# Transformer blocks with several attention kinds over 256 tokens

A Trainium2 kernel in Tile, and a series of changes to it. Each change is traced through the code, then its result is given.

The 256 rows are split into two streams of 128, written as Python generators that `tile_blocks` advances in turn, stream 1 some steps behind stream 0. Stream 0 loads each weight block by DMA, splits it into a `whi` and a `wlo` tile, and multiplies with three matmuls per k-tile into PSUM; stream 1 pops the same pair from `made` and reads it later. The pairs live in `wring` (8 slots per tag) and, while `self.W.extra` is set, every third pair lives in `wringx` (4 slots per tag). Most head work, normalisation and gating runs as side generators, with transposes and matmuls on TensorE and the rest on ScalarE, VectorE and GpSimd, and shares two `mm` and two `tr` banks with the main generators. Dependencies follow from the order in which the code writes and reads tiles, and a slot passes on only after all accesses to its tile.

## The inputs

The reference program's inputs, by name, type and shape:

~~~text
x: float32 [1, 256, 1024]
norm1_w: float32 [1, 1024]
w_in: float32 [1, 1024, 6656]
q_norm_w: float32 [1, 64]
k_norm_w: float32 [1, 64]
w_ret_out: float32 [1, 1024, 1024]
w_moba_out: float32 [1, 512, 1024]
w_o: float32 [1, 1024, 1024]
norm2_w: float32 [1, 1024]
w_ffn_gate: float32 [1, 1024, 2816]
w_ffn_up: float32 [1, 1024, 2816]
w_ffn_down: float32 [1, 2816, 1024]
p_2: float32 [2, 1, 256, 256]
ffn1_w_in_2: float32 [2, 1024, 5632]
ffn1_w_out_2: float32 [2, 2816, 1024]
ffn2_w_in_2: float32 [2, 1024, 5632]
ffn2_w_out_2: float32 [2, 2816, 1024]
ln_g_2: float32 [2, 4, 1024]
ln_b_2: float32 [2, 4, 1024]
ple_w_gate_2: float32 [2, 1024, 1024]
ple_b_gate_2: float32 [2, 1024]
ple_w_proj_2: float32 [2, 256, 1024]
fox_w_in_2: float32 [1, 1024, 3088]
fox_b_f_2: float32 [1, 16]
fox_w_o_2: float32 [1, 1024, 1024]
mla_w_dq_2: float32 [1, 1024, 384]
mla_q_norm_2: float32 [1, 384]
mla_w_uq_2: float32 [1, 384, 16, 192]
mla_w_o_2: float32 [1, 2048, 1024]
kv_w_down_2: float32 [1024, 320]
kv_norm_2: float32 [256]
kv_w_up_2: float32 [256, 16, 256]
~~~

## The kernel

This version passes the check below.

~~~python
import math
from contextlib import ExitStack
import numpy as np
import concourse.bass as bass
import concourse.tile as tile
from concourse import bacc, mybir
from concourse._compat import with_exitstack
F32 = mybir.dt.float32
F32R = mybir.dt.float32r
BF16 = mybir.dt.bfloat16
AF = mybir.ActivationFunctionType
ALU = mybir.AluOpType
AX = mybir.AxisListType
PSUM = bass.MemoryType.PSUM
P = 128
D = 1024
S = 256
HID = 2816
NCH = HID // 256
ALPHA = (2 * 2) ** 0.25
NEG = -1e30
LAG = 5
LAG_EXTRA = 5
RMS_LAG = 3
RAMP = 4
WARM = 0
W_BUFS = 8
RAW_BUFS = 3
W_EXTRA = 4
RAW_EXTRA = 2
class Weights:
    def __init__(self, nc, flat, raw, ring):
        self.nc, self.flat, self.raw, self.ring = nc, flat, raw, ring
        self.layout = {k: [] for k in flat}
        self.offset = {k: 0 for k in flat}
        self.made, self.count = {}, [0, 0]
        self.extra = None
    def get(self, t, key, kts, c0, n):
        i = self.count[t]
        self.count[t] += 1
        if t == 1:
            what, hi, lo = self.made.pop(i)
            assert what == (key, tuple(kts), c0, n)
            return hi, lo
        nc, w = self.nc, len(kts) * n
        assert w <= 1024
        off = self.offset[key]
        self.offset[key] = off + P * w
        self.layout[key].append((tuple(kts), c0, n))
        rawp, ring = self.raw, self.ring
        if self.extra is not None:
            rawp = self.extra[0] if i % (RAW_BUFS + RAW_EXTRA) < RAW_EXTRA else rawp
            ring = self.extra[1] if i % (W_BUFS + W_EXTRA) * W_EXTRA % (W_BUFS + W_EXTRA) < W_EXTRA else ring
        raw = rawp.tile([P, 1024], F32, tag="raw", name=f"raw{i}")
        hi = ring.tile([P, 1024], F32R, tag="whi", name=f"whi{i}")
        lo = ring.tile([P, 1024], F32R, tag="wlo", name=f"wlo{i}")
        nc.sync.dma_start(raw[:, :w], self.flat[key][off : off + P * w].rearrange("(p c) -> p c", p=P))
        nc.scalar.copy(hi[:, :w], raw[:, :w])
        for c in (slice(0, w // 2), slice(w // 2, w)):
            nc.vector.tensor_sub(lo[:, c], raw[:, c], hi[:, c].bitcast(F32))
        hi3 = hi[:, :w].rearrange("p (k n) -> p k n", k=len(kts))
        lo3 = lo[:, :w].rearrange("p (k n) -> p k n", k=len(kts))
        self.made[i] = ((key, tuple(kts), c0, n), hi3, lo3)
        return hi3, lo3
class Program:
    def __init__(self, ctx, tc, io, flat):
        self.tc, self.nc, self.io = tc, tc.nc, io
        pool = lambda name, bufs, **k: ctx.enter_context(tc.tile_pool(name=name, bufs=bufs, **k))
        self.const = pool("const", 1)
        self.resid = pool("resid", 1)
        self.xtp = pool("xtp", 4)
        self.tp = pool("tp", 6)
        self.gbp = pool("gbp", 3)
        self.work = pool("work", 5)
        self.small = pool("small", 8)
        self.mmp = pool("mmp", 2, space=PSUM)
        self.trp = pool("trp", 2, space=PSUM)
        self.accp = pool("accp", 2, space=PSUM)
        self.W = Weights(tc.nc, flat, pool("raw", RAW_BUFS), pool("wring", W_BUFS))
        self.bcache = {}
        self.sh = {}
        self.n = 0
        self.main = [self.run(0), self.run(1)]
        self.sides = [[], []]
        self.narrow = False
        self.after = None
        self.stage = self.extra = None
    def constants(self):
        nc, io = self.nc, self.io
        self.ident = self.const.tile([P, P], F32, name="ident")
        nc.sync.dma_start(self.ident, io["ident"])
        warm = self.work.tile([P, 1024], BF16, tag="w", name="warm")[:, :512]
        nc.vector.memset(warm, 0.0)
        bank = self.tr_bank()
        for _ in range(WARM):
            nc.tensor.matmul(bank, warm[:, :P], warm, start=True, stop=True)
        self.normw = self.const.tile([P, 2, 8], F32, name="normw")
        nc.sync.dma_start(self.normw, io["norm_w"])
        self.mhalf = self.const.tile([P, 8], F32, name="mhalf")
        nc.vector.memset(self.mhalf, -0.5)
    def mask_constants(self):
        nc, io = self.nc, self.io
        self.identb = self.const.tile([P, P], BF16, name="identb")
        nc.vector.tensor_copy(self.identb, self.ident)
        self.maskb = self.const.tile([P, 512], BF16, name="maskb")
        mf = self.wt("mf")
        nc.sync.dma_start(mf, io["mask"])
        nc.vector.tensor_copy(self.maskb, mf)
    def step(self, t):
        try:
            next(self.main[t])
        except StopIteration:
            return False
        for g in list(self.sides[t]):
            self.advance(t, g)
        return True
    def lag(self):
        return min(1 + self.W.count[0] // RAMP, LAG if self.W.extra is None else LAG_EXTRA)
    def advance(self, t, g):
        try:
            next(g)
        except StopIteration:
            self.sides[t].remove(g)
    def spawn(self, t, g):
        self.sides[t].append(g)
        self.advance(t, g)
        return g
    def join(self, t, g):
        while g in self.sides[t]:
            yield
    def idle(self, n):
        for _ in range(n):
            yield
    def open_stage(self, **pools):
        if self.extra is not None:
            self.extra.close()
            self.extra = self.W.extra = None
        self.stage = self.stage or ExitStack()
        enter = lambda name, bufs: self.stage.enter_context(self.tc.tile_pool(name=name, bufs=bufs, side="right"))
        return [enter(name, bufs) for name, bufs in pools.items()]
    def close_stage(self):
        self.stage.close()
        self.stage = None
        self.open_extra()
    def open_extra(self):
        self.extra = ExitStack()
        enter = lambda name, bufs: self.extra.enter_context(self.tc.tile_pool(name=name, bufs=bufs))
        self.W.extra = [enter("rawx", RAW_EXTRA), enter("wringx", W_EXTRA)]
    def wt(self, name, pool=None, tag="w", w=512, **k):
        self.n += 1
        return (pool or self.work).tile([P, w], F32, tag=tag, name=f"{name}{self.n}", **k)
    def sm(self, name, shape):
        self.n += 1
        return self.small.tile([P] + list(shape), F32, tag="s%d" % int(np.prod(shape)), name=f"{name}{self.n}")
    def mm_bank(self):
        self.n += 1
        return self.mmp.tile([P, 512], F32, tag="mm", name=f"mm{self.n}")
    def tr_bank(self):
        self.n += 1
        return self.trp.tile([P, 512], F32, tag="tr", name=f"tr{self.n}")
    def acc_bank(self, t):
        self.n += 1
        return self.accp.tile([P, 512], F32, tag=f"acc{t}", name=f"acc{self.n}")
    def bcast(self, t, name, ap, w=D):
        if t == 0:
            g = self.gbp.tile([P, D], F32, tag="gb", name=f"gb_{name}")[:, :w]
            if self.after is not None:
                self.nc.gpsimd.tensor_copy(g[:, :1], self.after)
            self.nc.scalar.dma_start(g, ap.partition_broadcast(P))
            self.bcache[name] = g
            return g
        return self.bcache.pop(name)
    def rsqrt(self, v, n, scale, eps):
        u = self.sm("u", [n])
        self.nc.vector.tensor_scalar(u, v, scale, eps, op0=ALU.mult, op1=ALU.add)
        r = self.sm("rs", [n])
        self.nc.gpsimd.tensor_tensor(r, u, self.mhalf[:, :n], op=ALU.pow)
        return r
    def pair(self, t, nk, kind="T"):
        self.n += 1
        pool = self.xtp if kind == "X" else self.tp
        return tuple(
            pool.tile([P, 4, P], F32R, tag=f"{kind}{t}", name=f"{kind}{w}{t}_{self.n}")[:, :nk] for w in ("hi", "lo")
        )
    def split(self, dst, ps, nk):
        ps3 = ps[:, : nk * P].rearrange("p (k n) -> p k n", k=nk)
        hi, lo = dst
        self.nc.scalar.copy(hi, ps3)
        self.nc.vector.tensor_sub(lo, ps3, hi.bitcast(F32))
        return dst
    def to_tr(self, src, nk):
        tr = self.tr_bank()
        for k in range(nk):
            self.nc.tensor.transpose(tr[:, k * P : (k + 1) * P], src[:, k * P : (k + 1) * P], self.ident)
        return tr
    def transpose_split(self, t, src, nk, kind="T"):
        return self.split(self.pair(t, nk, kind), self.to_tr(src, nk), nk)
    def gemm(self, t, out, xT, xks, key, kts, c0, n, start, stop):
        whi, wlo = self.W.get(t, key, kts, c0, n)
        for j, k in enumerate(xks):
            xhi, xlo = xT[k // 4]
            a = xhi[:, k % 4, :]
            b = xlo[:, k % 4, :]
            s, e = start and j == 0, stop and j == len(xks) - 1
            self.nc.tensor.matmul(out, a, whi[:, j, :], start=s, stop=False)
            self.nc.tensor.matmul(out, a, wlo[:, j, :], start=False, stop=False)
            self.nc.tensor.matmul(out, b, whi[:, j, :], start=False, stop=e)
    def full(self, t, out, xT, nk, key, c0, n, step=2):
        for k0 in range(0, nk, step):
            ks = list(range(k0, min(nk, k0 + step)))
            self.gemm(t, out, xT, ks, key, ks, c0, n, k0 == 0, ks[-1] == nk - 1)
            yield
    def partial(self, t, accs, xT, nk, key, k0, first, last):
        for n in range(2):
            if accs[n] is None:
                accs[n] = self.acc_bank(t)
            for q in range(0, nk, 2):
                self.gemm(t, accs[n], xT, [q, q + 1], key, [k0 + q, k0 + q + 1], n * 512, 512,
                          first and q == 0, last and q == nk - 2)
                yield
    def rms(self, t, x):
        ss = self.sm("ss", [2])
        for n, c in enumerate(self.halves(x)):
            self.nc.scalar.activation(self.wt("sq"), c, AF.Square, accum_out=ss[:, n : n + 1])
        s1 = self.sm("s1", [1])
        self.nc.vector.tensor_add(s1, ss[:, 0:1], ss[:, 1:2])
        return self.rsqrt(s1, 1, 1.0 / D, 1e-6)
    def scaled_T(self, t, x, w):
        out = []
        for n, c in enumerate(self.halves(x)):
            tr = self.to_tr(c, 4)
            hi, lo = self.pair(t, 4, "X")
            for k in range(4):
                ps, wk = tr[:, k * P : (k + 1) * P], w[:, 4 * n + k : 4 * n + k + 1]
                self.nc.scalar.activation(hi[:, k, :], ps, AF.Copy, scale=wk)
                self.nc.vector.scalar_tensor_tensor(
                    lo[:, k, :], ps, wk, hi[:, k, :].bitcast(F32), op0=ALU.mult, op1=ALU.subtract
                )
            out.append((hi, lo))
        return out
    def x_T(self, t, halves):
        return [self.transpose_split(t, h, 4, "X") for h in halves]
    def halves(self, x):
        return [x[:, n * 512 : (n + 1) * 512] for n in range(2)]
    def layer_norm(self, t, x, i, j, accs=None, alpha=1.0, eps=1e-5, final=False, ss=None):
        nc = self.nc
        g = self.bcast(t, f"g{i}{j}", self.io["ln_g"][i, j])
        b = self.bcast(t, f"b{i}{j}", self.io["ln_b"][i, j])
        if accs is not None:
            ss = self.sm("ss", [2])
            for n, c in enumerate(self.halves(x)):
                nc.vector.scalar_tensor_tensor(
                    c, c, alpha, accs[n], op0=ALU.mult, op1=ALU.add, accum_out=ss[:, n : n + 1]
                )
        nm = self.sm("nm", [1])
        nc.vector.tensor_scalar(nm, ss[:, 0:1], ss[:, 1:2], -1.0 / D, op0=ALU.add, op1=ALU.mult)
        vs = self.sm("vs", [2])
        for n, c in enumerate(self.halves(x)):
            nc.scalar.activation(self.wt("sq"), c, AF.Square, bias=nm, accum_out=vs[:, n : n + 1])
        yield
        v = self.sm("v", [1])
        nc.vector.tensor_add(v, vs[:, 0:1], vs[:, 1:2])
        rs = self.rsqrt(v, 1, 1.0 / D, eps)
        for n in range(2):
            c = slice(n * 512, (n + 1) * 512)
            nc.vector.scalar_tensor_tensor(x[:, c], x[:, c], nm, g[:, c], op0=ALU.add, op1=ALU.mult)
            if n == 0:
                yield
            nc.vector.scalar_tensor_tensor(x[:, c], x[:, c], rs, b[:, c], op0=ALU.mult, op1=ALU.add)
            if final:
                nc.scalar.dma_start(self.io["out"][t * P : (t + 1) * P, c], x[:, c])
            yield
    def row_rms(self, c, w, g):
        nc = self.nc
        sq = self.wt("sq")
        ss = self.sm("ss", [1])
        nc.scalar.activation(sq[:, :w], c[:, :w], AF.Square, accum_out=ss)
        rs = self.rsqrt(ss, 1, 1.0 / w, 1e-6)
        n = self.wt("n")
        nc.vector.scalar_tensor_tensor(n[:, :w], c[:, :w], rs, g, op0=ALU.mult, op1=ALU.mult)
        return n
    def ffn_hidden(self, t, ps, rs, out):
        nc = self.nc
        s = self.wt("sl")[:, :256]
        h = self.wt("hs", tag="hs", w=256, bufs=2)
        if rs is None:
            nc.scalar.activation(s, ps[:, 0:256], AF.Silu)
            nc.vector.tensor_mul(h, ps[:, 256:512], s)
        else:
            nc.scalar.activation(s, ps[:, 0:256], AF.Silu, scale=rs)
            nc.vector.scalar_tensor_tensor(h, ps[:, 256:512], rs, s, op0=ALU.mult, op1=ALU.mult)
        yield
        out.append(self.transpose_split(t, h, 2))
    def ffn(self, t, xT, gu, down, rs=None, last_extra=None):
        accs = [None, None]
        prev = None
        for c in range(NCH + 1):
            if t == 0 and c == last_extra:
                self.W.extra = None
            if c < NCH:
                ps = self.mm_bank()
                yield from self.full(t, ps, xT, 8, gu, c * 512, 512)
                hT = []
                new = (self.spawn(t, self.ffn_hidden(t, ps, rs, hT)), hT)
            if prev is not None:
                yield from self.join(t, prev[0])
                yield from self.partial(t, accs, prev[1], 2, down, 2 * (c - 1), c == 1, c == NCH)
            prev = new
        return accs
    def softmax_T(self, t, banks, scores, pT):
        nc, sp = self.nc, self.sp
        nk = P * (t + 1)
        pt = {}
        for heads in banks:
            hb = len(heads)
            w = hb * nk
            ps = self.tr_bank()
            ps3 = ps[:, :w].rearrange("p (h k) -> p h k", h=hb)
            for j, h in enumerate(heads):
                scores(h, ps[:, j * nk : (j + 1) * nk], j == 0)
            nc.tensor.matmul(
                ps3[:, :, t * P :], self.identb, self.maskb[:, : hb * P].rearrange("p (h k) -> p h k", h=hb),
                start=False, stop=True,
            )
            nm = self.sm("nm", [hb])
            nc.vector.tensor_reduce(nm, ps3, axis=AX.X, op=ALU.max, negate=True)
            pr = self.wt("pr", sp, f"pr{t}", 256 if self.narrow and t == 0 else 512)
            pr3 = pr[:, :w].rearrange("p (h k) -> p h k", h=hb)
            su = self.sm("su", [hb])
            for j in range(hb):
                nc.scalar.activation(pr3[:, j, :], ps3[:, j, :], AF.Exp, bias=nm[:, j : j + 1], accum_out=su[:, j : j + 1])
            rc = self.sm("rc", [hb])
            nc.vector.reciprocal(rc, su)
            nc.vector.tensor_mul(pr3, pr3, rc.unsqueeze(2).to_broadcast([P, hb, nk]))
            for j, h in enumerate(heads):
                pt[h] = pr3[:, j, :]
            yield
        for kb in range(t + 1):
            tr = self.tr_bank()
            for h in range(4):
                nc.tensor.transpose(tr[:, h * P : (h + 1) * P], pt[h][:, kb * P : (kb + 1) * P], self.ident)
            s = self.wt("pT", sp, "pT", bufs=3)
            nc.scalar.copy(s, tr)
            pT.append(s.rearrange("p (h q) -> p h q", h=4))
            yield
    def pv64(self, t, pT, vs, v0):
        po = self.tr_bank()
        for h in range(4):
            r0 = 64 * (h % 2)
            o = po[r0 : r0 + 64, (h // 2) * P : (h // 2 + 1) * P]
            for kb in range(t + 1):
                self.nc.tensor.matmul(
                    o, vs[kb][:, v0 + h * 64 : v0 + (h + 1) * 64], pT[kb][:, h, :], start=kb == 0, stop=kb == t
                )
        return po
    def first_block(self, t, x):
        nc, io, sh = self.nc, self.io, self.sh
        hT = self.scaled_T(t, x, self.normw[:, 0, :])
        rs = self.rms(t, x)
        if t == 0:
            self.sp, sc = self.open_stage(b1=2, b1c=1)
        sp = self.sp
        ps = self.mm_bank()
        yield from self.full(t, ps, hT, 8, "w_in", 0, 512)
        if t == 0:
            self.mask_constants()
            self.qkw = sc.tile([P, 2], F32, name="qkw")
            nc.sync.dma_start(self.qkw, io["qk_norm"])
            nc.vector.tensor_scalar_mul(self.qkw[:, 0:1], self.qkw[:, 0:1], 0.125)
            self.rot = []
            for u in range(2):
                r = sc.tile([P, 2, P], F32, name=f"rot{u}")
                nc.sync.dma_start(r, io["rot_ret"][u])
                self.rot.append(r)
            self.dm = sc.tile([P, 4, 2, P], F32, name="dm")
            nc.sync.dma_start(self.dm, io["decay"])
        mv = self.wt(f"mv{t}", sp, f"mv{t}", bufs=1)
        nc.scalar.activation(mv, ps, AF.Copy, scale=rs)
        sh["mv", t] = mv
        mobaT = self.pair(t, 4)
        sides = []
        for g in range(2):
            ps = self.mm_bank()
            yield from self.full(t, ps, hT, 8, "w_in", 512 + g * 512, 512)
            sides.append(self.spawn(t, self.moba_heads(t, g, ps, rs, mobaT)))
        accs = [None, None]
        late = None
        for g in range(2):
            base = 1536 + g * 1536
            ps = self.mm_bank()
            yield from self.full(t, ps, hT, 8, "w_in", base, 512)
            rv = self.wt("rv", sp, "rv", bufs=3)
            nc.scalar.activation(rv, ps, AF.Copy, scale=rs)
            sh["rv", t, g] = rv
            ps = self.mm_bank()
            yield from self.full(t, ps, hT, 8, "w_in", base + 512, 512)
            o = self.wt("ro", sp, "ro", bufs=2)
            ret = self.spawn(t, self.ret_heads(t, g, ps, rs, o))
            if late is not None:
                yield from self.join(t, late[0])
                yield from self.partial(t, accs, late[1], 4, "w_ret", 0, True, False)
            ps = self.mm_bank()
            yield from self.full(t, ps, hT, 8, "w_in", base + 1024, 512)
            retT = []
            late = (self.spawn(t, self.ret_gate(t, ps, rs, o, ret, retT)), retT)
        mT, mixes = [], []
        for n in range(2):
            ps = self.mm_bank()
            yield from self.full(t, ps, hT, 8, "w_in", 4608 + n * 1024, 512)
            sg = self.wt("sga", sp, f"pr{t}")
            nc.scalar.activation(sg, ps, AF.Sigmoid, scale=rs)
            ps = self.mm_bank()
            yield from self.full(t, ps, hT, 8, "w_in", 5120 + n * 1024, 512)
            sb = self.wt("sgb", sp, f"pr{t}")
            nc.scalar.activation(sb, ps, AF.Sigmoid, scale=rs)
            if n == 0:
                yield from self.join(t, late[0])
                yield from self.partial(t, accs, late[1], 4, "w_ret", 4, False, True)
                for g in sides:
                    yield from self.join(t, g)
            nc.vector.tensor_mul(sg, accs[n], sg)
            ps = self.mm_bank()
            yield from self.full(t, ps, [mobaT], 4, "w_moba", n * 512, 512)
            mixes.append(self.spawn(t, self.mix(t, ps, sg, sb, mT)))
        accs = [None, None]
        for kk in range(2):
            yield from self.join(t, mixes[kk])
            yield from self.partial(t, accs, [mT[kk]], 4, "w_o", 4 * kk, kk == 0, kk == 1)
        for n in range(2):
            c = slice(n * 512, (n + 1) * 512)
            nc.vector.tensor_add(x[:, c], x[:, c], accs[n])
        rs = self.rms(t, x)
        if t == 0:
            self.after = self.const.tile([P, 1], F32, name="after")
            nc.gpsimd.tensor_copy(self.after, rs)
        yield from self.idle(RMS_LAG)
        hT = self.scaled_T(t, x, self.normw[:, 1, :])
        if t == 1:
            self.close_stage()
        accs = yield from self.ffn(t, hT, "ffn_gu", "ffn_down", rs)
        for n in range(2):
            c = slice(n * 512, (n + 1) * 512)
            nc.vector.tensor_add(x[:, c], x[:, c], accs[n])
        yield from self.idle(3)
        return self.x_T(t, self.halves(x))
    def mix(self, t, ps, sg, sb, mT):
        nc = self.nc
        nc.vector.tensor_mul(sb, ps, sb)
        nc.vector.tensor_add(sg, sg, sb)
        yield
        mT.append(self.transpose_split(t, sg, 4))
    def moba_heads(self, t, g, ps, rs, mobaT):
        nc, sh, sp = self.nc, self.sh, self.sp
        qk = self.wt("qk", sp, "qk")
        nc.scalar.activation(qk, ps, AF.Copy, scale=rs)
        qk3 = qk.rearrange("p (h d) -> p h d", h=8)
        sq = self.wt("sq")
        nc.scalar.activation(sq, qk, AF.Square)
        ss = self.sm("ss", [8])
        nc.vector.tensor_reduce(ss, sq.rearrange("p (h d) -> p h d", h=8), axis=AX.X, op=ALU.add)
        rs = self.rsqrt(ss, 8, 1.0 / 64, 1e-6)
        nc.vector.tensor_mul(qk3, qk3, rs.unsqueeze(2).to_broadcast([P, 8, 64]))
        yield
        yield
        tr3 = self.to_tr(qk, 4).rearrange("p (k n) -> p k n", k=4)
        qT = sp.tile([P, 2, P], F32, tag="qT", bufs=3, name=f"mqT{t}{g}")
        if t == 0:
            sh["mk", g] = sp.tile([P, 2, S], F32, tag="kT", bufs=3, name=f"mkT{g}")
        kT = sh["mk", g]
        nc.scalar.activation(qT, tr3[:, 0:2, :], AF.Copy, scale=self.qkw[:, 0:1])
        nc.scalar.activation(kT[:, :, t * P : (t + 1) * P], tr3[:, 2:4, :], AF.Copy, scale=self.qkw[:, 1:2])
        yield
        def scores(h, out, first):
            r = slice(64 * (h % 2), 64 * (h % 2) + 64)
            nc.tensor.matmul(out, qT[r, h // 2, :], kT[r, h // 2, : P * (t + 1)], start=first, stop=False)
        pT = []
        yield from self.softmax_T(t, ((0, 2), (1, 3)), scores, pT)
        po = self.pv64(t, pT, [sh["mv", u] for u in range(t + 1)], g * 256)
        self.split([m[:, 2 * g : 2 * g + 2, :] for m in mobaT], po, 2)
    def rotate(self, dst, src, table, half, nv):
        nc = self.nc
        w = 2 * half
        s4 = src.rearrange("p (v s h) -> p v s h", v=nv, s=2)
        tmp = self.wt("rt")[:, : nv * w]
        t4 = tmp.rearrange("p (v s h) -> p v s h", v=nv, s=2)
        nc.vector.tensor_mul(
            dst.rearrange("p (v w) -> p v w", v=nv),
            src.rearrange("p (v w) -> p v w", v=nv),
            table[:, 0, :].unsqueeze(1).to_broadcast([P, nv, w]),
        )
        for s in range(2):
            nc.vector.tensor_mul(
                t4[:, :, s, :],
                s4[:, :, 1 - s, :],
                table[:, 1, s * half : (s + 1) * half].unsqueeze(1).to_broadcast([P, nv, half]),
            )
        nc.vector.tensor_add(dst, dst, tmp)
    def ret_heads(self, t, g, ps, rs, o):
        nc, sh, sp = self.nc, self.sh, self.sp
        qk = self.wt("rqk", sp, "qk")
        raw = self.wt("rqr")
        nc.scalar.activation(raw, ps, AF.Copy, scale=rs)
        self.rotate(qk, raw, self.rot[t], 64, 4)
        yield
        tr3 = self.to_tr(qk, 4).rearrange("p (k n) -> p k n", k=4)
        qT = sp.tile([P, 2, P], F32, tag="qT", bufs=3, name=f"rqT{t}{g}")
        if t == 0:
            sh["rk", g] = sp.tile([P, 2, S], F32, tag="kT", bufs=3, name=f"rkT{g}")
        kT = sh["rk", g]
        nc.scalar.copy(qT, tr3[:, 0:2, :])
        nc.scalar.copy(kT[:, :, t * P : (t + 1) * P], tr3[:, 2:4, :])
        yield
        pss = self.tr_bank()
        w = 256 * (t + 1)
        ps4 = pss[:, :w].rearrange("p (h b n) -> p h b n", h=2, b=t + 1)
        for h in range(2):
            for b in range(t + 1):
                nc.tensor.matmul(ps4[:, h, b, :], kT[:, h, b * P : (b + 1) * P], qT[:, h, :], start=True, stop=True)
        s = self.wt("rs", sp, "pT", bufs=3)
        s4 = s[:, :w].rearrange("p (h b n) -> p h b n", h=2, b=t + 1)
        dm = self.dm[:, 2 * g : 2 * g + 2, 1 - t :, :]
        if t == 0:
            nc.vector.tensor_mul(s4[:, :, 0, :], ps4[:, :, 0, :], dm[:, :, 0, :])
        else:
            nc.vector.tensor_mul(s, pss, dm.rearrange("p h b n -> p (h b n)"))
        yield
        po = self.tr_bank()
        for h in range(2):
            for b in range(t + 1):
                nc.tensor.matmul(
                    po[:, h * 256 : (h + 1) * 256],
                    s4[:, h, b, :],
                    sh["rv", b, g][:, h * 256 : (h + 1) * 256],
                    start=b == 0,
                    stop=b == t,
                )
        st = self.sm("st", [2, 6])
        mv = self.sm("mv", [2, 2])
        for h in range(2):
            nc.vector.bn_stats(st[:, h, :], po[:, h * 256 : (h + 1) * 256])
            nc.vector.bn_aggr(mv[:, h, :], st[:, h, :])
        rs = self.rsqrt(mv[:, :, 1], 2, 1.0, 1e-5)
        for h in range(2):
            c = slice(h * 256, (h + 1) * 256)
            nc.vector.tensor_scalar(
                o[:, c], po[:, c], mv[:, h, 0:1], rs[:, h : h + 1], op0=ALU.subtract, op1=ALU.mult
            )
    def ret_gate(self, t, ps, rs, o, ret, retT):
        nc = self.nc
        sg = self.wt("rg")
        nc.scalar.activation(sg, ps, AF.Silu, scale=rs)
        assert ret not in self.sides[t]
        nc.vector.tensor_mul(o, o, sg)
        yield
        retT.append(self.transpose_split(t, o, 4))
    def fox(self, t, x, xT):
        nc, io, sh = self.nc, self.io, self.sh
        if t == 0:
            self.sp, sc = self.open_stage(fox=2, foxc=1)
            self.bf = sc.tile([P, 16], F32, name="bf")
            nc.scalar.dma_start(self.bf, io["fox_b"].partition_broadcast(P))
            self.tri = sc.tile([P, 2, P], F32, name="tri")
            nc.scalar.dma_start(self.tri, io["tri"])
            self.logf = [sc.tile([P, 16], F32, name=f"logf{u}") for u in range(2)]
            self.cum = [sc.tile([P, 16], F32, name=f"cum{u}") for u in range(2)]
        sp = self.sp
        ps = self.mm_bank()
        self.gemm(t, ps[:, :16], xT, list(range(8)), "fox_f", list(range(8)), 0, 16, True, True)
        yield
        self.spawn(t, self.fox_forget(t, ps))
        vt = self.wt(f"fv{t}", sp, f"fv{t}", D, bufs=1)
        sh["fv", t] = vt
        for n in range(2):
            ps = self.mm_bank()
            yield from self.full(t, ps, xT, 8, "fox_in", n * 512, 512)
            nc.scalar.copy(vt[:, n * 512 : (n + 1) * 512], ps)
        heads = []
        for g in range(4):
            ps = self.mm_bank()
            yield from self.full(t, ps, xT, 8, "fox_in", 1024 + g * 512, 512)
            oT = []
            heads.append((self.spawn(t, self.fox_heads(t, g, ps, oT)), oT))
        accs = [None, None]
        for g in range(4):
            yield from self.join(t, heads[g][0])
            yield from self.partial(t, accs, heads[g][1], 2, "fox_o", 2 * g, g == 0, g == 3)
        if t == 1:
            self.close_stage()
        self.spawn(t, self.layer_norm(t, x, 0, 1, accs, ALPHA))
        yield from self.idle(self.lag())
        return self.x_T(t, self.halves(x))
    def fox_forget(self, t, ps):
        nc = self.nc
        z, a, e, u, l = (self.sm(k, [16]) for k in "zaeul")
        nc.vector.tensor_add(z, ps[:, :16], self.bf)
        nc.vector.scalar_tensor_tensor(a, z, -1.0, z, op0=ALU.mult, op1=ALU.max)
        nc.scalar.activation(e, a, AF.Exp, scale=-1.0)
        nc.vector.tensor_scalar_add(u, e, 1.0)
        nc.scalar.activation(l, u, AF.Ln)
        c, r = self.sm("c", [16]), self.sm("r", [16])
        nc.vector.tensor_scalar_sub(c, u, 1.0)
        nc.vector.tensor_sub(c, e, c)
        nc.vector.reciprocal(r, u)
        nc.vector.tensor_mul(c, c, r)
        nc.vector.tensor_add(l, l, c)
        nc.vector.scalar_tensor_tensor(self.logf[t], z, 0.0, l, op0=ALU.min, op1=ALU.subtract)
        yield
        yield
        yield
        pc = self.tr_bank()
        for b in range(t + 1):
            nc.tensor.matmul(pc[:, :16], self.tri[:, 0 if b == t else 1, :], self.logf[b], start=b == 0, stop=b == t)
        nc.vector.tensor_copy(self.cum[t], pc[:, :16])
    def fox_heads(self, t, g, ps, oT):
        nc, sh, sp = self.nc, self.sh, self.sp
        ps3 = ps.rearrange("p (h d) -> p h d", h=8)
        qk = sp.tile([P, 8, 66], F32, tag="fqk", name=f"fqk{t}{g}")
        nc.scalar.mul(qk[:, 0:4, 0:64], ps3[:, 0:4, :], 0.125)
        nc.vector.tensor_copy(qk[:, 4:8, 0:64], ps3[:, 4:8, :])
        cg = self.cum[t][:, 4 * g : 4 * g + 4]
        nc.gpsimd.memset(qk[:, 0:4, 64], 1.0)
        nc.gpsimd.memset(qk[:, 4:8, 65], 1.0)
        nc.gpsimd.tensor_copy(qk[:, 0:4, 65], cg)
        nc.vector.tensor_scalar_mul(qk[:, 4:8, 64], cg, -1.0)
        yield
        qT = sp.tile([66, 4, P], F32, tag="fqT", name=f"fqT{t}{g}")
        if t == 0:
            sh["fk", g] = sp.tile([66, 4, S], F32, tag="fkT", bufs=3, name=f"fkT{g}")
        kT = sh["fk", g]
        for s, dst in ((0, qT), (1, kT[:, :, t * P : (t + 1) * P])):
            tr = self.tr_bank()
            for h in range(4):
                nc.tensor.transpose(tr[:66, h * P : (h + 1) * P], qk[:, 4 * s + h, :], self.ident)
            nc.scalar.copy(dst, tr[:66, :].rearrange("p (h n) -> p h n", h=4))
        yield
        def scores(h, out, first):
            nc.tensor.matmul(out, qT[:, h, :], kT[:, h, : P * (t + 1)], start=first, stop=False)
        pT = []
        yield from self.softmax_T(t, ((0, 1, 2, 3),) if t == 0 else ((0, 1), (2, 3)), scores, pT)
        po = self.pv64(t, pT, [sh["fv", b] for b in range(t + 1)], g * 256)
        oT.append(self.split(self.pair(t, 2), po, 2))
    def kv_down(self, t, xT):
        nc, io = self.nc, self.io
        if t == 0:
            (sc,) = self.open_stage(mlac=1)
            self.open_extra()
            self.mrot = []
            for u in range(2):
                r = sc.tile([P, 2, 64], F32, name=f"mrot{u}")
                nc.scalar.dma_start(r, io["rot_mla"][u])
                self.mrot.append(r)
            self.kvn = sc.tile([P, 256], F32, name="kvn")
            nc.scalar.dma_start(self.kvn, io["kv_norm"].partition_broadcast(P))
            self.krT = sc.tile([P, S], F32, name="krT")
            self.cT = [
                tuple(sc.tile([P, 2, P], F32R, tag=f"cT{w}{u}", name=f"cT{w}{u}") for w in ("hi", "lo"))
                for u in range(2)
            ]
        ps = self.mm_bank()
        yield from self.full(t, ps[:, :320], xT, 8, "kv_down", 0, 320, step=3)
        self.spawn(t, self.kv_latent(t, ps))
    def kv_latent(self, t, ps):
        nc, sp = self.nc, self.sp
        c = self.wt("ckv")
        nc.scalar.copy(c[:, :320], ps[:, :320])
        n = self.row_rms(c, 256, self.kvn)
        kr = self.wt("kr")
        self.rotate(kr[:, 0:64], c[:, 256:320], self.mrot[t], 32, 1)
        nc.vector.tensor_copy(kr[:, 64:128], kr[:, 0:64])
        yield
        yield
        self.split(self.cT[t], self.to_tr(n, 2), 2)
        nc.scalar.copy(self.krT[:, t * P : (t + 1) * P], self.to_tr(kr, 1)[:, :P])
    def kv_up(self, t, g):
        nc, sh, sp = self.nc, self.sh, self.sp
        ps = self.mm_bank()
        yield from self.full(t, ps, [self.cT[t]], 2, "kv_up", g * 1024, 512)
        self.spawn(t, self.keys_T(t, g, ps))
        ps = self.mm_bank()
        yield from self.full(t, ps, [self.cT[t]], 2, "kv_up", g * 1024 + 512, 512)
        v = self.wt("mlav", sp, "mlav", bufs=6)
        nc.scalar.copy(v, ps)
        sh["mlav", t, g] = v
    def keys_T(self, t, g, ps):
        nc, sh, sp = self.nc, self.sh, self.sp
        kn = self.wt("kn")
        nc.scalar.copy(kn, ps)
        yield
        if t == 0:
            sh["kn", g] = sp.tile([P, 4, S], F32, tag="knT", bufs=3, name=f"knT{g}")
        tr = self.to_tr(kn, 4)
        nc.scalar.copy(sh["kn", g][:, :, t * P : (t + 1) * P], tr.rearrange("p (k n) -> p k n", k=4))
    def mla(self, t, x, xT):
        nc = self.nc
        if t == 0:
            self.narrow = True
            (self.sp,) = self.open_stage(mla=2)
        for g in range(2):
            yield from self.kv_up(t, g)
        xT = yield from xT(1)
        ps = self.mm_bank()
        yield from self.full(t, ps[:, :384], xT, 8, "mla_dq", 0, 384)
        c = self.wt("cq")
        nc.scalar.copy(c[:, :384], ps[:, :384])
        n = self.row_rms(c, 384, self.bcast(t, "qn", self.io["mla_q_norm"], 384))
        yield from self.idle(3)
        cqT = [self.transpose_split(t, n, 3, "X")]
        heads = []
        def queries(g):
            ps = self.mm_bank()
            yield from self.full(t, ps, cqT, 3, "mla_uq", g * 768, 512)
            pr = self.mm_bank()
            yield from self.full(t, pr[:, :256], cqT, 3, "mla_uq", g * 768 + 512, 256, step=3)
            oT = []
            heads.append((self.spawn(t, self.mla_heads(t, g, ps, pr, oT)), oT))
        accs = [None, None]
        def out(g):
            yield from self.join(t, heads[g][0])
            yield from self.partial(t, accs, heads[g][1], 4, "mla_o", 4 * g, g == 0, g == 3)
        yield from queries(0)
        yield from self.kv_up(t, 2)
        yield from queries(1)
        yield from out(0)
        yield from queries(2)
        yield from self.kv_up(t, 3)
        yield from queries(3)
        for g in range(1, 4):
            yield from out(g)
        if t == 1:
            self.close_stage()
        self.spawn(t, self.layer_norm(t, x, 1, 1, accs, ALPHA))
        yield from self.idle(self.lag())
        return self.x_T(t, self.halves(x))
    def mla_heads(self, t, g, ps, pr, oT):
        nc, sh, sp = self.nc, self.sh, self.sp
        scale = 192.0**-0.5
        nk = P * (t + 1)
        qn = self.wt("qn", sp, "qn")
        nc.scalar.mul(qn, ps, scale)
        qs = self.wt("qs")[:, :256]
        nc.scalar.mul(qs, pr[:, :256], scale)
        qr = self.wt("qr", sp, "qr", 256)
        self.rotate(qr, qs, self.mrot[t], 32, 4)
        yield
        qnT = sp.tile([P, 4, P], F32, tag="qnT", name=f"qnT{t}{g}")
        nc.scalar.copy(qnT, self.to_tr(qn, 4).rearrange("p (k n) -> p k n", k=4))
        qrT = sp.tile([P, 2, P], F32, tag="qrT", name=f"qrT{t}{g}")
        nc.scalar.copy(qrT, self.to_tr(qr, 2)[:, :256].rearrange("p (k n) -> p k n", k=2))
        knT = sh["kn", g]
        yield
        def scores(h, out, first):
            r = slice(64 * (h % 2), 64 * (h % 2) + 64)
            nc.tensor.matmul(out, qnT[:, h, :], knT[:, h, :nk], start=first, stop=False)
            nc.tensor.matmul(out, qrT[r, h // 2, :], self.krT[r, :nk], start=False, stop=False)
        pT = []
        yield from self.softmax_T(t, ((0, 2), (1, 3)), scores, pT)
        po = self.tr_bank()
        for h in range(4):
            for b in range(t + 1):
                nc.tensor.matmul(
                    po[:, h * P : (h + 1) * P],
                    sh["mlav", b, g][:, h * P : (h + 1) * P],
                    pT[b][:, h, :],
                    start=b == 0,
                    stop=b == t,
                )
        oT.append(self.split(self.pair(t, 4), po, 4))
    def ple(self, t, x, i, final):
        nc, io = self.nc, self.io
        pr = self.wt("p", tag="hs", w=256, bufs=2)
        nc.scalar.dma_start(pr, io["p"][i, t * P : (t + 1) * P, :])
        pT = [self.transpose_split(t, pr, 2)]
        bias = self.bcast(t, f"ple{i}", io["ple_b"][i])
        accs = [None, None]
        yield from self.partial(t, accs, pT, 2, f"ple_p{i}", 0, True, True)
        yield from self.idle(self.lag() - 2)
        xT = self.x_T(t, self.halves(x))
        ss = self.sm("ss", [2])
        for n in range(2):
            c = slice(n * 512, (n + 1) * 512)
            ps = self.mm_bank()
            yield from self.full(t, ps, xT, 8, f"ple_g{i}", n * 512, 512)
            g = self.wt("pg")
            nc.vector.tensor_add(g, ps, bias[:, c])
            nc.scalar.activation(g, g, AF.Sigmoid)
            nc.vector.tensor_mul(g, accs[n], g)
            nc.vector.scalar_tensor_tensor(
                x[:, c], x[:, c], ALPHA, g, op0=ALU.mult, op1=ALU.add, accum_out=ss[:, n : n + 1]
            )
        ln = self.spawn(t, self.layer_norm(t, x, i, 3, final=final, ss=ss))
        yield from self.idle(self.lag())
        yield from self.join(t, ln)
        if not final:
            return self.x_T(t, self.halves(x))
    def run(self, t):
        nc = self.nc
        x = self.resid.tile([P, D], F32, name=f"x{t}")
        for c in (slice(0, 512), slice(512, 1024)):
            nc.sync.dma_start(x[:, c], self.io["x"][t * P : (t + 1) * P, c])
        if t == 0:
            self.constants()
        xT = yield from self.first_block(t, x)
        for i in range(2):
            if i == 1:
                yield from self.kv_down(t, xT)
            accs = yield from self.ffn(t, xT, f"f1_gu{i}", f"f1_d{i}", last_extra=NCH - 2 if i == 1 else None)
            self.spawn(t, self.layer_norm(t, x, i, 0, accs, 2 * ALPHA, 4e-5))
            self.after = None
            def normed(n):
                yield from self.idle(n)
                return self.x_T(t, self.halves(x))
            if i == 0:
                xT = yield from normed(self.lag())
                xT = yield from self.fox(t, x, xT)
            else:
                xT = yield from self.mla(t, x, normed)
            accs = yield from self.ffn(t, xT, f"f2_gu{i}", f"f2_d{i}")
            self.spawn(t, self.layer_norm(t, x, i, 2, accs, 2 * ALPHA, 4e-5))
            xT = yield from self.ple(t, x, i, i == 1)
@with_exitstack
def tile_blocks(ctx: ExitStack, tc: tile.TileContext, io, flat):
    prog = Program(ctx, tc, io, flat)
    alive = True
    behind = 0
    while alive:
        alive = prog.step(0)
        behind += 1
        while behind > prog.lag():
            prog.step(1)
            behind -= 1
    while prog.step(1):
        pass
    prog.extra.close()
    return prog.W.layout
def _constants():
    c = {"ident": np.eye(P, dtype=np.float32)}
    tri = np.where(np.arange(P)[None, :] <= np.arange(P)[:, None], 0.0, NEG).astype(np.float32)
    c["mask"] = np.tile(tri, (1, 4))
    le = (np.arange(P)[:, None] <= np.arange(P)[None, :]).astype(np.float32)
    c["tri"] = np.stack([le, np.ones((P, P), np.float32)], 1)
    h = np.arange(4, dtype=np.float32)
    lg = np.log1p(-np.exp2(-5.0 - h)).astype(np.float32).astype(np.float64)
    m, n = np.arange(P)[:, None], np.arange(P)[None, :]
    dec = np.zeros((P, 4, 2, P))
    for i in range(4):
        dec[:, i, 0] = np.exp((n + P - m) * lg[i])
        dec[:, i, 1] = np.where(n >= m, np.exp(np.maximum(n - m, 0) * lg[i]), 0.0)
    c["decay"] = (dec * P**-0.5).astype(np.float32)
    def rot(half):
        inv = (np.float32(10000.0) ** (-np.arange(half, dtype=np.float32) / np.float32(half))).astype(np.float32)
        ang = (np.arange(S, dtype=np.float32)[:, None] * inv[None, :]).astype(np.float32).astype(np.float64)
        cos, sin = np.cos(ang), np.sin(ang)
        tab = np.stack([np.concatenate([cos, cos], 1), np.concatenate([-sin, sin], 1)], 1)
        return tab.reshape(2, P, 2, 2 * half).astype(np.float32)
    c["rot_ret"], c["rot_mla"] = rot(64), rot(32)
    return c
def _cols(w, *spans):
    return np.concatenate([w[:, a:b] for a, b in spans], axis=1)
def kernel(
    x, norm1_w, w_in, q_norm_w, k_norm_w, w_ret_out, w_moba_out, w_o, norm2_w, w_ffn_gate,
    w_ffn_up, w_ffn_down, p_2, ffn1_w_in_2, ffn1_w_out_2, ffn2_w_in_2, ffn2_w_out_2, ln_g_2,
    ln_b_2, ple_w_gate_2, ple_b_gate_2, ple_w_proj_2, fox_w_in_2, fox_b_f_2, fox_w_o_2,
    mla_w_dq_2, mla_q_norm_2, mla_w_uq_2, mla_w_o_2, kv_w_down_2, kv_norm_2, kv_w_up_2,
):
    from concourse.bass_utils import run_bass_kernel_spmd as _run
    A = np.asarray
    wi = A(w_in)[0]
    rq, rk, rv, rg, mq, mk, mv, ga, gb = np.cumsum([0, 512, 512, 1024, 1024, 512, 512, 512, 1024])
    spans = [(mv, mv + 512)]
    for g in range(2):
        spans += [(mq + 256 * g, mq + 256 * g + 256), (mk + 256 * g, mk + 256 * g + 256)]
    for g in range(2):
        spans += [(rv + 512 * g, rv + 512 * g + 512), (rq + 256 * g, rq + 256 * g + 256),
                  (rk + 256 * g, rk + 256 * g + 256), (rg + 512 * g, rg + 512 * g + 512)]
    for g in range(2):
        spans += [(ga + 512 * g, ga + 512 * g + 512), (gb + 512 * g, gb + 512 * g + 512)]
    def gate_up(gate, up):
        parts = []
        for c in range(NCH):
            parts += [gate[:, 256 * c : 256 * c + 256], up[:, 256 * c : 256 * c + 256]]
        return np.concatenate(parts, axis=1)
    fi = A(fox_w_in_2)[0]
    fspans = [(2048, 3072)]
    for g in range(4):
        fspans += [(256 * g, 256 * g + 256), (1024 + 256 * g, 1280 + 256 * g)]
    up = A(kv_w_up_2)
    uq = A(mla_w_uq_2)[0]
    upc, uqc = [], []
    for g in range(4):
        hs = slice(4 * g, 4 * g + 4)
        upc += [up[:, hs, :128].reshape(256, 512), up[:, hs, 128:].reshape(256, 512)]
        uqc += [uq[:, hs, :128].reshape(384, 512), uq[:, hs, 128:].reshape(384, 256)]
    mats = {
        "w_in": _cols(wi, *spans), "w_ret": A(w_ret_out)[0], "w_moba": A(w_moba_out)[0], "w_o": A(w_o)[0],
        "ffn_gu": gate_up(A(w_ffn_gate)[0], A(w_ffn_up)[0]), "ffn_down": A(w_ffn_down)[0],
        "fox_f": fi[:, 3072:], "fox_in": _cols(fi, *fspans), "fox_o": A(fox_w_o_2)[0],
        "kv_down": A(kv_w_down_2), "kv_up": np.concatenate(upc, axis=1),
        "mla_dq": A(mla_w_dq_2)[0], "mla_uq": np.concatenate(uqc, axis=1), "mla_o": A(mla_w_o_2)[0],
    }
    for i in range(2):
        for f, win, wout in (("f1", ffn1_w_in_2, ffn1_w_out_2), ("f2", ffn2_w_in_2, ffn2_w_out_2)):
            w = A(win)[i]
            mats[f"{f}_gu{i}"] = gate_up(w[:, :HID], w[:, HID:])
            mats[f"{f}_d{i}"] = A(wout)[i]
        mats[f"ple_g{i}"] = A(ple_w_gate_2)[i]
        mats[f"ple_p{i}"] = A(ple_w_proj_2)[i]
    qk = np.stack([np.tile(A(q_norm_w)[0], 2), np.tile(A(k_norm_w)[0], 2)], axis=1)
    norms = np.stack([A(w)[0].reshape(8, P).T for w in (norm1_w, norm2_w)], axis=1)
    host = {
        "x": A(x)[0], "norm_w": norms, "qk_norm": qk, "p": A(p_2)[:, 0],
        "ln_g": A(ln_g_2), "ln_b": A(ln_b_2), "ple_b": A(ple_b_gate_2), "fox_b": A(fox_b_f_2)[0],
        "mla_q_norm": A(mla_q_norm_2)[0], "kv_norm": A(kv_norm_2),
    }
    host.update(_constants())
    nc = bacc.Bacc("TRN2", target_bir_lowering=False, num_devices=1)
    io = {
        k: nc.dram_tensor(f"in_{k}", list(v.shape), mybir.dt.from_np(v.dtype), kind="ExternalInput").ap()
        for k, v in host.items()
    }
    flat = {
        k: nc.dram_tensor(f"w_{k}", [v.size], mybir.dt.from_np(v.dtype), kind="ExternalInput").ap()
        for k, v in mats.items()
    }
    io["out"] = nc.dram_tensor("out", [S, D], F32, kind="ExternalOutput").ap()
    with tile.TileContext(nc) as tc:
        layout = tile_blocks(tc, io, flat)
    feed = {f"in_{k}": np.ascontiguousarray(v) for k, v in host.items()}
    for k, w in mats.items():
        parts = []
        for kts, c0, n in layout[k]:
            rows = w[kts[0] * P : (kts[-1] + 1) * P, c0 : c0 + n].reshape(len(kts), P, n)
            parts.append(rows.transpose(1, 0, 2).reshape(-1))
        feed[f"w_{k}"] = np.concatenate(parts)
        assert feed[f"w_{k}"].size == w.size
    r = _run(nc, [feed], core_ids=[0])
    return r.results[0]["out"].reshape(1, S, D)
~~~

## The check

Each version is built for the chip and then run in the instruction-level simulator with its race detector on. The run must end, and the outputs must be finite and agree with the reference within bounds. A version can fail by a data race (a PSUM bank conflict among them), a semaphore race, a deadlock, NaN or inf, wrong values, a read of memory that it has not written, or a refusal by the build. The simulator fills memory that was never written with NaN and refuses most reads of bytes that still belong to an earlier tile. Tile gives a tile its slot at its first write; tiles of one tag take their slots in the order in which the code first writes them, while other ready work may be reordered; a deadlock over slots is found when the kernel is built.

## Change 1, to the kernel above

~~~diff
--- before.py
+++ after.py
@@ -22,7 +22,6 @@
 LAG = 5
 LAG_EXTRA = 5
 RMS_LAG = 3
-RAMP = 4
 WARM = 0
 W_BUFS = 8
 RAW_BUFS = 3
@@ -115,7 +114,7 @@
             self.advance(t, g)
         return True
     def lag(self):
-        return min(1 + self.W.count[0] // RAMP, LAG if self.W.extra is None else LAG_EXTRA)
+        return LAG if self.extra is None else LAG_EXTRA
     def advance(self, t, g):
         try:
             next(g)
@@ -291,12 +290,10 @@
             nc.vector.scalar_tensor_tensor(h, ps[:, 256:512], rs, s, op0=ALU.mult, op1=ALU.mult)
         yield
         out.append(self.transpose_split(t, h, 2))
-    def ffn(self, t, xT, gu, down, rs=None, last_extra=None):
+    def ffn(self, t, xT, gu, down, rs=None):
         accs = [None, None]
         prev = None
         for c in range(NCH + 1):
-            if t == 0 and c == last_extra:
-                self.W.extra = None
             if c < NCH:
                 ps = self.mm_bank()
                 yield from self.full(t, ps, xT, 8, gu, c * 512, 512)
@@ -461,7 +458,6 @@
         rs = self.rsqrt(ss, 8, 1.0 / 64, 1e-6)
         nc.vector.tensor_mul(qk3, qk3, rs.unsqueeze(2).to_broadcast([P, 8, 64]))
         yield
-        yield
         tr3 = self.to_tr(qk, 4).rearrange("p (k n) -> p k n", k=4)
         qT = sp.tile([P, 2, P], F32, tag="qT", bufs=3, name=f"mqT{t}{g}")
         if t == 0:
@@ -803,14 +799,14 @@
         for i in range(2):
             if i == 1:
                 yield from self.kv_down(t, xT)
-            accs = yield from self.ffn(t, xT, f"f1_gu{i}", f"f1_d{i}", last_extra=NCH - 2 if i == 1 else None)
+            accs = yield from self.ffn(t, xT, f"f1_gu{i}", f"f1_d{i}")
             self.spawn(t, self.layer_norm(t, x, i, 0, accs, 2 * ALPHA, 4e-5))
             self.after = None
             def normed(n):
                 yield from self.idle(n)
                 return self.x_T(t, self.halves(x))
             if i == 0:
-                xT = yield from normed(self.lag())
+                xT = yield from normed(LAG)
                 xT = yield from self.fox(t, x, xT)
             else:
                 xT = yield from self.mla(t, x, normed)
~~~

The change drops the ramp from `lag()`, keys it to `self.extra`, removes the early `self.W.extra = None` in `ffn`, takes one `yield` out of `moba_heads` and idles `normed` by `LAG`. Two things are to be checked: whether stream 1 has read every `wringx` tile before `mla` reaches `self.extra.close()`, and whether the `tr`, `qT` and `kT` slots still free up in `moba_heads`' new order.

Each gemm ends its step with a `yield`, and `lag()` returns 5 either way, so stream 1 trails by five steps. With the last `f1_d1` gemm in stream 0's step m, `self.extra.close()` runs in step m+1 with stream 1 through m-5. Five pairs are unread, two of them in `wringx`. A slot passes on only after all its readers, so `mla` tiles on those bytes wait. The readers need no such tile: stream 1's chunk 10 bank is already open, its `sl` (step m-3) follows stream 0's step m+2 and precedes the second `kn` of step m+4, and the first `keys_T` holds only one of two `tr` banks. The reads finish and the bytes pass on.

`moba_heads` now transposes in its spawn's step, and two copies into `qT` and `kT` free the bank. `qT` is last read two steps later, before three more are written. The fourth `kT` tile is written in stream 0's step 33, with stream 1 through 27; stream 1 last reads the first in step 11. Every slot frees.

Verdict: it passes the check.

Result: the version passed the check.

## Change 2, to the kernel above

~~~diff
--- before.py
+++ after.py
@@ -810,7 +810,7 @@
                 yield from self.idle(n)
                 return self.x_T(t, self.halves(x))
             if i == 0:
-                xT = yield from normed(self.lag())
+                xT = yield from normed(LAG)
                 xT = yield from self.fox(t, x, xT)
             else:
                 xT = yield from self.mla(t, x, normed)
@@ -820,16 +820,13 @@
 @with_exitstack
 def tile_blocks(ctx: ExitStack, tc: tile.TileContext, io, flat):
     prog = Program(ctx, tc, io, flat)
-    alive = True
-    behind = 0
-    while alive:
-        alive = prog.step(0)
-        behind += 1
-        while behind > prog.lag():
-            prog.step(1)
-            behind -= 1
-    while prog.step(1):
-        pass
+    alive = [True, True]
+    step = 0
+    while any(alive):
+        for t in range(2):
+            if alive[t] and step >= t * LAG:
+                alive[t] = prog.step(t)
+        step += 1
     prog.extra.close()
     return prog.W.layout
 def _constants():
~~~

The change replaces the driver loop in `tile_blocks` by one that keeps stream 1 `LAG` steps behind from the start, and makes `normed` idle by `LAG`. Two things are to be checked: whether the `whi` and `wlo` tiles held for stream 1 fit `W_BUFS` from the first step, and whether stream 1 has read its `wringx` tiles when `fox` reaches `self.extra.close()`.

Iteration k gives stream 0 its step k+1 and, from k = 5, stream 1 its step k-4. Before stream 0's step n, stream 1 has done n-6. A step makes at most one pair, so five pairs are unread and one is new: six tiles each of `whi` and `wlo` against `W_BUFS = 8`. Inside `mla`, stream 1's longer `softmax_T` costs it one `join` step, which makes seven. `raw` tiles are read only by stream 0's own copy and subtractions. The ring fits from the first step.

Let stream 0's last `f1_d0` gemm be in step m. `normed(LAG)` yields in steps m+1 to m+5, and `fox` calls `open_stage` in step m+6, when stream 1 has done exactly m steps. Its gemm of step m read the last pair, so nothing in `wringx` is outstanding. The other idles are constants or come from `lag()`, which returns 5 to both streams since both limits are 5, so the step counts agree here. Before `mla`, `last_extra` sends the final 14 pairs to `wring` alone.

Verdict: it passes the check.

Result: the version passed the check.

## Change 3, on top of change 1

~~~diff
--- before.py
+++ after.py
@@ -20,7 +20,7 @@
 ALPHA = (2 * 2) ** 0.25
 NEG = -1e30
 LAG = 5
-LAG_EXTRA = 5
+LAG_EXTRA = 7
 RMS_LAG = 3
 WARM = 0
 W_BUFS = 8
~~~

The change raises `LAG_EXTRA` from 5 to 7, so stream 1 may trail by seven steps while `self.extra` is open. Two things are to be checked: whether the weights made but not yet read by stream 1 fit the `wring` and `wringx` slots, given that each stream evaluates `idle(self.lag())` separately, and whether every `wringx` tile is read before `open_stage` calls `self.extra.close()`.

`lag()` gives 5 with `self.extra` None and 7 otherwise. At `fox`'s end stream 0 idles 5, while stream 1 has just run `close_stage` and idles 7, so its work trails by 7 + 2 = 9 steps. Nine unread pairs and one new put at most four in `wringx` and seven in `wring`, which fits 4 and 8.

Let stream 0's last `f1_d1` gemm be in step m, its pair in `wringx`. Step m+1 closes `self.extra`. Pools through `wring` take about 152 KiB, `mlac` 7, `mla` 48; the Trainium skill's SBUF page leaves about 208, so `mla` lies over `wringx`. The lag drops to 5 but the work trails by 7, so stream 1's work of step m-3 follows stream 0's step m+4.

The first value bank cannot be copied to `v` until stream 1 reads that pair, which needs its chunk 10 hidden. That chunk's bank waits for `sl`, tag `w`, written in code after the second `kn`. That `kn` needs a third bank, and `mmp` has two. The circle is closed.

Verdict: it deadlocks.

Result: the version deadlocked.

~~~text
DeadlockException: Deadlock detected!
Tile gb_g11_11875 (needed by I-11876, InstDMACopy from kernel.py::168) is waiting for a slot of tag 'gb' of pool 'gbp' (bufs=3); all of that tag's slots are held by gb_b10_10284, gb_g10_10282, gb_qn_10568.
Tile mm1006_10373 (needed by I-10381, InstMatmult from kernel.py::204) is waiting for a slot of tag 'mm' of pool 'mmp' (bufs=2); all of that tag's slots are held by mm1001_10328, mm1003_10343.
Tile whi389_10538 (needed by I-10541, InstTensorCopy from kernel.py::57) is waiting for a slot of tag 'whi' of pool 'wring' (bufs=8); all of that tag's slots are held by whi380_10234, whi382_10303, whi383_10345, whi384_10375, whi385_10399, whi386_10463, whi387_10482, whi388_10501.
[cut]
~~~

## Change 4, on top of change 1

~~~diff
--- before.py
+++ after.py
@@ -20,7 +20,7 @@
 ALPHA = (2 * 2) ** 0.25
 NEG = -1e30
 LAG = 5
-LAG_EXTRA = 5
+LAG_EXTRA = 8
 RMS_LAG = 3
 WARM = 0
 W_BUFS = 8
~~~

The change sets `LAG_EXTRA` to 8 instead of 5, which lengthens stream 1's allowed distance and the `idle(self.lag())` waits while `self.extra` is open. Two things are to be checked: whether stream 1 has finished with `wringx` when `fox`, `kv_down` and `mla` call `open_stage`, and whether the `whi` and `wlo` tiles awaiting stream 1 never outnumber their `W_BUFS + W_EXTRA` slots.

At `fox`'s end stream 0 idles 5, with `self.extra` None, and stream 1 idles 8, after `close_stage`. Its work then trails by 8 + 3 = 11 steps. `fox` and `kv_down` each open with three pairs unread, whose gemms go to PSUM banks already open, so those reads complete. At `mla` eleven are unread, four in `wringx`, including the last `f1_d1` pair.

In that `f1` block, eleven unread and one new make 12 pairs, 8 outside the multiples of three and 4 on them, exactly the slots. Earlier, the first `f2_gu0` pair is made before stream 1's `close_stage` reopens `self.extra`, so `wring` is asked for nine; stream 1's read of that pair does not wait for the ninth, so that wait ends.

Let that last gemm be in step m. Pools through `wring` take about 152 KiB, `mlac` 7 and `mla` 48 of the 208 in the Trainium skill's SBUF page, so `mla` lies over `wringx`. After the close the work trails by 8. The first value bank waits to be copied to `v` until the last pair is read, which needs stream 1's chunk 10. That chunk's bank waits for `sl` of step m-3, after stream 0's step m+5; the second `kn` of step m+4 precedes it in tag `w` and needs a third bank. `mmp` has two, so nothing moves.

Verdict: it deadlocks.

Result: the version deadlocked.

~~~text
DeadlockException: Deadlock detected!
Tile gb_g11_11862 (needed by I-11863, InstDMACopy from kernel.py::168) is waiting for a slot of tag 'gb' of pool 'gbp' (bufs=3); all of that tag's slots are held by gb_b10_10261, gb_g10_10259, gb_qn_10552.
Tile mm1006_10367 (needed by I-10375, InstMatmult from kernel.py::204) is waiting for a slot of tag 'mm' of pool 'mmp' (bufs=2); all of that tag's slots are held by mm1001_10328, mm1003_10337.
Tile whi389_10514 (needed by I-10517, InstTensorCopy from kernel.py::57) is waiting for a slot of tag 'whi' of pool 'wring' (bufs=8); all of that tag's slots are held by whi380_10222, whi382_10280, whi383_10339, whi384_10369, whi385_10393, whi386_10457, whi387_10476, whi388_10495.
[cut]
~~~

## Change 5, on top of change 2

~~~diff
--- before.py
+++ after.py
@@ -20,9 +20,7 @@
 ALPHA = (2 * 2) ** 0.25
 NEG = -1e30
 LAG = 5
-LAG_EXTRA = 5
 RMS_LAG = 3
-RAMP = 4
 WARM = 0
 W_BUFS = 8
 RAW_BUFS = 3
@@ -114,8 +112,6 @@
         for g in list(self.sides[t]):
             self.advance(t, g)
         return True
-    def lag(self):
-        return min(1 + self.W.count[0] // RAMP, LAG if self.W.extra is None else LAG_EXTRA)
     def advance(self, t, g):
         try:
             next(g)
@@ -291,12 +287,10 @@
             nc.vector.scalar_tensor_tensor(h, ps[:, 256:512], rs, s, op0=ALU.mult, op1=ALU.mult)
         yield
         out.append(self.transpose_split(t, h, 2))
-    def ffn(self, t, xT, gu, down, rs=None, last_extra=None):
+    def ffn(self, t, xT, gu, down, rs=None):
         accs = [None, None]
         prev = None
         for c in range(NCH + 1):
-            if t == 0 and c == last_extra:
-                self.W.extra = None
             if c < NCH:
                 ps = self.mm_bank()
                 yield from self.full(t, ps, xT, 8, gu, c * 512, 512)
@@ -587,7 +581,7 @@
         if t == 1:
             self.close_stage()
         self.spawn(t, self.layer_norm(t, x, 0, 1, accs, ALPHA))
-        yield from self.idle(self.lag())
+        yield from self.idle(LAG)
         return self.x_T(t, self.halves(x))
     def fox_forget(self, t, ps):
         nc = self.nc
@@ -697,7 +691,7 @@
             (self.sp,) = self.open_stage(mla=2)
         for g in range(2):
             yield from self.kv_up(t, g)
-        xT = yield from xT(1)
+        xT = yield from xT(LAG - 4)
         ps = self.mm_bank()
         yield from self.full(t, ps[:, :384], xT, 8, "mla_dq", 0, 384)
         c = self.wt("cq")
@@ -729,7 +723,7 @@
         if t == 1:
             self.close_stage()
         self.spawn(t, self.layer_norm(t, x, 1, 1, accs, ALPHA))
-        yield from self.idle(self.lag())
+        yield from self.idle(LAG)
         return self.x_T(t, self.halves(x))
     def mla_heads(self, t, g, ps, pr, oT):
         nc, sh, sp = self.nc, self.sh, self.sp
@@ -773,7 +767,7 @@
         bias = self.bcast(t, f"ple{i}", io["ple_b"][i])
         accs = [None, None]
         yield from self.partial(t, accs, pT, 2, f"ple_p{i}", 0, True, True)
-        yield from self.idle(self.lag() - 2)
+        yield from self.idle(LAG - 2)
         xT = self.x_T(t, self.halves(x))
         ss = self.sm("ss", [2])
         for n in range(2):
@@ -788,7 +782,7 @@
                 x[:, c], x[:, c], ALPHA, g, op0=ALU.mult, op1=ALU.add, accum_out=ss[:, n : n + 1]
             )
         ln = self.spawn(t, self.layer_norm(t, x, i, 3, final=final, ss=ss))
-        yield from self.idle(self.lag())
+        yield from self.idle(LAG)
         yield from self.join(t, ln)
         if not final:
             return self.x_T(t, self.halves(x))
@@ -803,7 +797,7 @@
         for i in range(2):
             if i == 1:
                 yield from self.kv_down(t, xT)
-            accs = yield from self.ffn(t, xT, f"f1_gu{i}", f"f1_d{i}", last_extra=NCH - 2 if i == 1 else None)
+            accs = yield from self.ffn(t, xT, f"f1_gu{i}", f"f1_d{i}")
             self.spawn(t, self.layer_norm(t, x, i, 0, accs, 2 * ALPHA, 4e-5))
             self.after = None
             def normed(n):
~~~

The change deletes `lag()` and its constants, writes the idles in terms of `LAG`, and removes the `last_extra` cutoff from `ffn`. Two things are to be checked: whether each `x_T` call follows `layer_norm`'s last write to `x` under the `LAG` and `LAG - 4` idles, and whether no `wringx` tile in `made` is still unread by stream 1 when `mla` calls `open_stage`.

`layer_norm` is spawned in step m+1, after the last gemm in step m. The spawn and the advances ending steps m+1, m+2 and m+3 reach its four yields, so its last write to `x` is in step m+3. After `idle(LAG)`, `x_T` runs in step m+6. `ple` spends two gemm steps and `LAG - 2` idles, and `mla` four `kv_up` steps and `LAG - 4`, so both also reach step m+6. Each `x_T` reads finished rows.

Without the cutoff every third `f1` pair stays in `wringx`. `mla` calls `open_stage` in step m+1 with stream 1 through m-5: five pairs are unread, two of them in `wringx`. Their slots pass on only after stream 1's reads, and `mla` tiles on those bytes wait. The reads depend on none of them: stream 1's chunk 10 bank is open since its step m-7, its `sl` in step m-3 comes after the first `kn` and before the second (step m+4), and one of two `tr` banks remains for its transposes. The four `partial` gemms run and release the bytes.

Verdict: it passes the check.

Result: the version passed the check.

## Change 6, to the kernel above

~~~diff
--- before.py
+++ after.py
@@ -20,9 +20,8 @@
 ALPHA = (2 * 2) ** 0.25
 NEG = -1e30
 LAG = 5
-LAG_EXTRA = 5
+LAG_EXTRA = 8
 RMS_LAG = 3
-RAMP = 4
 WARM = 0
 W_BUFS = 8
 RAW_BUFS = 3
@@ -115,7 +114,7 @@
             self.advance(t, g)
         return True
     def lag(self):
-        return min(1 + self.W.count[0] // RAMP, LAG if self.W.extra is None else LAG_EXTRA)
+        return LAG if self.W.extra is None else LAG_EXTRA
     def advance(self, t, g):
         try:
             next(g)
~~~

The change removes the `RAMP` term from `lag()` and raises `LAG_EXTRA` to 8, so the lag is 5 without `self.W.extra` and 8 with it. Two things are to be checked: whether stream 1 reads all `wringx` tiles before `self.extra.close()` in `open_stage`, and whether the `whi` and `wlo` slots suffice when the two streams evaluate `idle(self.lag())` on different sides of `close_stage`.

`fox` and `kv_down` open after stream 0 idled 8 steps, with stream 1 trailing by 8, so the last pair is already read. Stream 1 idles 5 in `normed` against 8, then 8 against 5 at `fox`'s end, which cancels. Before `mla`, `last_extra` keeps the final 14 pairs out of `wringx` and stream 1 trails by 5. Every close finds `wringx` read.

Inside `mla`, stream 1's extra `softmax_T` yield costs one `join` step. At its end stream 0 idles 5, with `self.W.extra` None, and stream 1 idles 8 after `close_stage`. Its work then trails by 8 + 1 + 3 = 12.

`f2_gu1` starts at i = 422. Counting pairs from 0, stream 0 reaches pair 16, chunk 3's first, with stream 1 through pair 3. Pairs 4 to 15 fill all 12 slots; pair 16 belongs in `wringx`, held by 4, 7, 10 and 13. Stream 1 frees pair 4 by opening its chunk 1 `mm` bank, which code order puts after stream 0's chunk 3 bank, first written by pair 16. Each waits for the other.

Verdict: it deadlocks.

Result: the version deadlocked.

~~~text
DeadlockException: Deadlock detected!
Tile gb_g13_13794 (needed by I-13795, InstDMACopy from kernel.py::168) is waiting for a slot of tag 'gb' of pool 'gbp' (bufs=3); all of that tag's slots are held by gb_b12_13460, gb_g12_13458, gb_ple1_13481.
Tile whi438_12304 (needed by I-12307, InstTensorCopy from kernel.py::57) is waiting for a slot of tag 'whi' of pool 'wringx' (bufs=4); all of that tag's slots are held by whi426_12069, whi429_12118, whi432_12171, whi435_12235.
Tile whi442_12396 (needed by I-12399, InstTensorCopy from kernel.py::57) is waiting for a slot of tag 'whi' of pool 'wring' (bufs=8); all of that tag's slots are held by whi427_12089, whi428_12103, whi433_12184, whi434_12197, whi436_12258, whi437_12284, whi439_12335, whi440_12354.
[cut]
~~~
